# A change to a kernel

A Trainium2 kernel in Tile. Each change is traced through the code before it is run; then its result is given, and at the end why.

## The inputs

From the reference program:

~~~python
D_MODEL = 1024
BATCH = 1
SEQ = 512
DEPTH = 2
HEAD_DIM = 64
NSA_Q_HEADS = 6
NSA_KV_HEADS = 2
NSA_HPG = NSA_Q_HEADS // NSA_KV_HEADS
NSA_WIDTH = NSA_Q_HEADS * HEAD_DIM
N_BRANCH = 3
NSA_KV_COLS = N_BRANCH * 2 * NSA_KV_HEADS * HEAD_DIM
CMP_BLOCK = 32
CMP_STRIDE = 16
CMP_HIDDEN = 64
SEL_BLOCK = 64
SEL_TOP_N = 16
WINDOW = 512
FORCE_SCORE = 1.0e4
GLA_HEADS = 6
GLA_DK = 32
GLA_DV = 64
GLA_WIDTH = GLA_HEADS * GLA_DV
GLA_GATE_RANK = 16
GLA_GATE_NORM = 16.0
GLA_CHUNK = 64
POOL_WINDOWS = (2, 4, 8, 16)
POOL_GROUPS = 4
POOL_GROUP = 64
POOL_WIDTH = POOL_GROUPS * POOL_GROUP
MIX_WIDTH = NSA_WIDTH + GLA_WIDTH + POOL_WIDTH
SPLIT_SIZES = (NSA_WIDTH, NSA_KV_COLS, NSA_Q_HEADS * N_BRANCH,
               GLA_HEADS * GLA_DK, GLA_HEADS * GLA_DK, GLA_WIDTH, GLA_GATE_RANK, GLA_WIDTH,
               POOL_WIDTH)
P_IN = sum(SPLIT_SIZES)
D_FF = 4 * D_MODEL
ROPE_THETA = 500000.0
ROPE_DIM = HEAD_DIM // 4
Q_BLOCK = 128
SEL_Q_BLOCK = 32
LN_EPS = 1e-5
NA_QC = 16
def setup_inputs(seed=0):
    out = dict(first_inputs(seed))
    for name, value in second_inputs(seed + 1).items():
        if name != "x":
            out[name + "_2"] = value
    return out
def setup_inputs(seed=0):
    import zlib
    import numpy as np
    out = dict(_drawn_inputs(seed))
    spreads = {}
    factors = {'cmp_pos': 8.815,
     'gla_w_gate2': 2.931,
     'gla_b_gate': 8.0,
     'gla_norm_g': 22.282,
     'pool_scale': 25.904,
     'b_sink_2': 8.0}
    for name, (base, spread) in spreads.items():
        noise = np.random.default_rng([zlib.crc32(name.encode()), seed]).standard_normal(out[name].shape)
        drawn = base * np.exp(spread * noise) if base else spread * noise
        out[name] = __import__('jax').numpy.asarray(drawn.astype(out[name].dtype))
    for name, factor in factors.items():
        out[name] = (out[name] * factor).astype(out[name].dtype)
    return out
~~~

## The kernel

This version passes the check below. Parts that the changes do not touch are left out, as marked.

~~~python
from contextlib import ExitStack
import numpy as np
import concourse.bacc as _bacc
import concourse.bass as bass
import concourse.tile as _tile
from concourse import mybir
from concourse._compat import with_exitstack
from concourse.bass_utils import run_bass_kernel_spmd
F32 = mybir.dt.float32
F32R = mybir.dt.float32r
BF16 = mybir.dt.bfloat16
I32 = mybir.dt.int32
AF = mybir.ActivationFunctionType
OP = mybir.AluOpType
AX = mybir.AxisListType
PSUM = bass.MemoryType.PSUM
S, D = 512, 1024
NT = S // 128
KT = D // 128
ALPHA = 4 ** 0.25
NEG = -1e30
FF1, FF2 = 4096, 2816
P_IN = 2594
GLA0 = 1170
POOL_W = (2, 4, 8, 16)
RAW, WHL = 3, 4
XRAW, XWHL = 3, 2
RS1 = 1 + 3.2e-7
HP = 300
HPA = 100
OMM, SMM = 0, 0
HT, HF, HN = 1, 1, 5
AF_ = (0, 1, 4, 5)
AR = (0, 1, 2, 3)
HPB = 300
POPS = (1, 1, 2, 2)
POPB = 2
# ... lines 38 to 41 left out
    def rope(tok):
        ang = (tok.astype(f)[:, :, None] * inv).astype(f).astype(np.float64)
        c, s = np.cos(ang).astype(f), np.sin(ang).astype(f)
        return np.concatenate([c, c], -1), np.concatenate([-s, s], -1)
# ... lines 46 to 80 left out
def dap(x, off, dims):
    return bass.AP(tensor=x.tensor, offset=x.offset + off, ap=[list(d) for d in dims])
@with_exitstack
def tile_kernel(ctx: ExitStack, tc, a, out, stop=None):
    nc = tc.nc
    pe, act, dve, pool_e, sp = nc.tensor, nc.scalar, nc.vector, nc.gpsimd, nc.sync
    def mk(es, name, bufs, space=None):
        kw = {"space": space} if space else {}
        return es.enter_context(tc.tile_pool(name=name, bufs=bufs, **kw))
# ... lines 90 to 93 left out
    def open_extra():
        es = ExitStack()
        extra.extend((mk(es, "xraw", XRAW), mk(es, "xwhl", XWHL)))
        es.callback(extra.clear)
        return es
# ... lines 99 to 107 left out
    cst = cp.tile([128, 384], F32, name="cst")
    sp.dma_start(cst, a["c_cst"])
    ident = cst[:, 0:128]
# ... lines 111 to 115 left out
    def axt(name="ax", pool=None):
        if pool is None:
            turn[0] += 1
            pool = (ax, sx)[turn[0] % 2]
        return pool.tile([128, 512], F32, tag="ax", name=name)
    def mmt(name="mm"):
        return mm.tile([128, 512], F32, tag="mm", name=name)
    def split(h, l, src):
        act.copy(h, src)
        dve.tensor_tensor(l, src, h, OP.subtract)
    def unit(srcs, shape, gk=None):
# ... lines 127 to 132 left out
        raw = rp.tile([128, 1024], F32, tag="raw", name="raw")
# ... lines 134 to 140 left out
        wh = wp.tile([128, 1024], F32R, tag="wh", name="wh")[:, :2 * n]
        wl = wp.tile([128, 1024], F32R, tag="wl", name="wl")[:, :2 * n]
# ... lines 143 to 154 left out
        return (wh.rearrange("p (a b) -> p a b", a=2), wl.rearrange("p (a b) -> p a b", a=2))
    def mm3(ps, sh, sl, mh, ml, start, stop):
        pe.matmul(ps, sh, mh, start=start, stop=False)
        pe.matmul(ps, sl, mh, start=False, stop=False)
        pe.matmul(ps, sh, ml, start=False, stop=stop)
    def rsqrt(src, n, mul, eps):
        x = s_p.tile([128, n], F32, tag="rsx", name="rsx")
        dve.tensor_scalar(x, src, mul, eps, op0=OP.mult, op1=OP.add)
        return rsqrt_of(x, n)
    def rsqrt_of(x, n, post=1.0):
        y, b, xa, xb = (s_p.tile([128, n], F32, tag="rs" + i, name="rs" + i) for i in "ybpq")
# ... lines 166 to 177 left out
    def bcast_row(row_ap, n, tag="g"):
        t = g_p.tile([128, n], F32, tag=tag, name=tag)
        sp.dma_start(t, dap(row_ap, 0, [[0, 128], [1, n]]))
        return t
    gT = cp.tile([128, KT, 24], F32, name="gT")
    def load_gains():
        grow = t_p.tile([24, D], F32, tag="t4", name="grow")
        sp.dma_start(grow[0:16, :], a["norm_g_2"].rearrange("l n d -> (l n) d"))
        for i, nm in enumerate(("ln1_g", "ln1_b", "ln2_g", "ln2_b")):
            sp.dma_start(grow[16 + 2 * i:18 + 2 * i, :], a[nm])
        def turned():
            gps = axt()
            for k in range(KT):
                pe.transpose(gps[:, k * 24:(k + 1) * 24], grow[:, k * 128:(k + 1) * 128], ident[:24, :24])
            dve.tensor_copy(gT.rearrange("p k n -> p (k n)"), gps[:, :KT * 24])
        later.append(turned)
    def load_mask(dst, c0):
        for c in range(0, dst.shape[1], 512):
            n = min(512, dst.shape[1] - c)
            v = t_p.tile([128, 512], F32, tag="gv", name="mskf")[:, :n]
            sp.dma_start(v, a["c_msk"][:, c0 + c:c0 + c + n])
            dve.tensor_copy(dst[:, c:c + n], v)
    def xT_tiles(p):
        return (p.tile([128, KT, S], F32R, tag="xh", name="xh"),
                p.tile([128, KT, S], F32R, tag="xl", name="xl"))
    def part_T(src, t, xT, k0, n):
        ps = axt().rearrange("p (j c) -> p j c", j=4)[:, :n]
        for j in range(n):
            pe.transpose(ps[:, j, :], src[:, j * 128:(j + 1) * 128], ident)
        split(xT[0][:, k0:k0 + n, t * 128:(t + 1) * 128], xT[1][:, k0:k0 + n, t * 128:(t + 1) * 128], ps)
    def to_T(src, t, xT, gi=None, bi=None):
        for q in range(2):
# ... lines 210 to 214 left out
            if gi is not None:
                v = t_p.tile([128, 4, 128], F32, tag="gv", name="gv")
# ... lines 217 to 223 left out
    def nat_tok(x, k, t):
        return x[:, k, t * 128:(t + 1) * 128]
    def perm_tok(x, k, t):
        return x[:, k, t:S:4]
    def gemm_T(xT, wsrc, shape, cons, sel=nat_tok, nk=KT, gi=None, pre=None):
        n = int(np.prod(shape[1:]))
        pss = [mm.tile([128, 512], F32, tag="mm", name="mm") for _ in range(NT)]
# ... lines 231 to 241 left out
    def gemm_steps(xT, wsrc, shape, cons, gi=None):
        n = int(np.prod(shape[1:]))
        us, pss = {}, {}
        def step(hf, ku):
# ... lines 246 to 251 left out
            for t in (2 * hf, 2 * hf + 1):
# ... lines 253 to 256 left out
                if ku == KT // 2 - 1:
                    cons(t, pss[t][:, :n])
        return [lambda hf=hf, ku=ku: step(hf, ku) for hf in range(2) for ku in range(KT // 2)]
    def cols(w, c0, n, ld):
        return lambda ku: dap(w, ku * 256 * ld + c0, [[ld, 128], [128 * ld, 2], [1, n]])
    def down_group(*args, **kw):
        for step in down_steps(*args, **kw):
            step()
    def down_steps(hid, w, row0, first, last, init, done, gi=None, us=None):
        us = {} if us is None else us
        def get(cc, u):
            r = row0 + u * 256
            if (cc, r) not in us:
                us[cc, r] = unit(dap(w, r * D + cc * 512, [[D, 128], [128 * D, 2], [1, 512]]), (2, 512),
                                 None if gi is None else (gi, r // 128))
            return us[cc, r]
        order = [(t, cc) for t in range(NT) for cc in range(2)] if last else \
                [(t, cc) for cc in range(2) for t in range(NT)]
        def step(t, cc):
            ps = mm.tile([128, 512], F32, tag="mm", name="mm")
            for f, (hh, hl) in enumerate(hid):
                wh, wl = get(cc, f // 2)
                mm3(ps, hh[:, t * 128:(t + 1) * 128], hl[:, t * 128:(t + 1) * 128],
                    wh[:, f % 2], wl[:, f % 2], f == 0, f == len(hid) - 1)
            sl = slice(cc * 512, cc * 512 + 512)
            if first:
                init(t, cc, sl, ps)
            else:
                dve.tensor_tensor(acc[t][:, sl], acc[t][:, sl], ps, OP.add)
            if last and cc == 1:
                done(t)
        return [lambda t=t, cc=cc: step(t, cc) for t, cc in order]
    def tiles(C, k0, k1):
        return [(C[0][:, k, :], C[1][:, k, :]) for k in range(k0, k1)]
    acc = [None] * NT
    h = [None] * NT
    def new_acc(t):
        acc[t] = a_p.tile([128, D], F32, tag="acc", name="acc")
    def init_res(t, cc, sl, ps):
        if cc == 0:
            new_acc(t)
        dve.scalar_tensor_tensor(acc[t][:, sl], h[t][:, sl], ALPHA, ps, op0=OP.mult, op1=OP.add)
    def init_copy(t, cc, sl, ps):
        if cc == 0:
            new_acc(t)
        act.copy(acc[t][:, sl], ps)
    def layer_norm(t, xT, gi, bi, g_b, b_b):
        st = s_p.tile([128, 12], F32, tag="bn", name="bn")
        mv = s_p.tile([128, 2], F32, tag="mv", name="mv")
        for q in range(2):
            dve.bn_stats(st[:, q * 6:q * 6 + 6], acc[t][:, q * 512:(q + 1) * 512])
        dve.bn_aggr(mv, st)
        if xT is None:
            dve.scalar_tensor_tensor(h[t], acc[t], mv[:, 0:1], g_b, op0=OP.subtract, op1=OP.mult)
            r = rsqrt(mv[:, 1:2], 1, 1.0, 1e-5)
            dve.scalar_tensor_tensor(h[t], h[t], r, b_b, op0=OP.mult, op1=OP.add)
            return
        r = rsqrt(mv[:, 1:2], 1, 1.0, 1e-5)
        dve.tensor_scalar(h[t], acc[t], mv[:, 0:1], r, op0=OP.subtract, op1=OP.mult)
        to_T(h[t], t, xT, gi, bi)
        def rest():
            dve.tensor_tensor(h[t], h[t], g_b, OP.mult)
            dve.tensor_tensor(h[t], h[t], b_b, OP.add)
        later.append(rest)
    later = []
    def run_later():
        for f in later:
            f()
        later.clear()
    def rms(src, post=1.0):
        ss = s_p.tile([128, 2], F32, tag="ss", name="ss")
        for q in range(2):
            scr = t_p.tile([128, 512], BF16, tag="gv", name="scr")
            act.activation(scr, src[:, q * 512:(q + 1) * 512], AF.Square, scale=D ** -0.5, accum_out=ss[:, q:q + 1])
        x = s_p.tile([128, 1], F32, tag="rsx", name="rsx")
        dve.scalar_tensor_tensor(x, ss[:, 0:1], 1e-6, ss[:, 1:2], op0=OP.add, op1=OP.add)
        return rsqrt_of(x, 1, post)
    def rms_T(t, xT):
        r = rms(h[t])
        xn = acc[t]
        for q in range(2):
            mark["act"] = act.activation(xn[:, q * 512:(q + 1) * 512], h[t][:, q * 512:(q + 1) * 512], AF.Copy,
                                         scale=r)
        if t == HT:
            hold[:] = [()] * HF + [(mark["dve"].ins, mark["act"].ins)] * HN
        to_T(xn, t, xT)
    def rms_add(t, y, g_b, post):
        yg = t_p.tile([128, D], F32, tag="t4", name="yg")
        r = rms(y, post)
        for q in range(2):
            sl = slice(q * 512, q * 512 + 512)
            dve.tensor_tensor(yg[:, sl], y[:, sl], g_b[:, sl], OP.mult)
        for q in range(2):
            sl = slice(q * 512, q * 512 + 512)
            dve.scalar_tensor_tensor(h[t][:, sl], yg[:, sl], r, h[t][:, sl], op0=OP.mult, op1=OP.add)
    def finish():
        for t in range(NT):
            sp.dma_start(out[t * 128:(t + 1) * 128, :], h[t])
    def hid_slot(C, s, f):
        return C[0][:, s * 4 + f, :], C[1][:, s * 4 + f, :]
    def ffn1(l, xT, C, tmp_p, done):
        w = a["w_up"][l]
        def up(g, halves):
            pss = [mm.tile([128, 512], F32, tag="mm", name="mm") for _ in range(4)]
            us = [None] * 4
            for hf in range(halves):
                n = S // halves
                ts = slice(hf * n, hf * n + n)
                for ku in range(4):
                    if hf == 0:
# ... lines 367 to 369 left out
                    for f in range(4):
                        fs_ = slice(f * 128, f * 128 + 128)
                        for j in range(2):
                            k = ku * 2 + j
# ... lines 374 to 379 left out
            for f in range(4):
                rl = tmp_p.tile([128, S], F32, tag="rl", name="rl")
# ... lines 382 to 384 left out
                split(hh, hl, rl)
                hid.append((hh, hl))
            return hid
        def dn(g, hid):
            down_group(hid, a["w_down"][l], g * 512, g == 0, g == G - 1, init_res, done)
        G = FF1 // 512
        prev = None
        for g in range(G):
            cur = up(g, 2 if g == 0 else 1)
            run_later()
            if prev is not None:
                dn(g - 1, prev)
            prev = cur
        dn(G - 1, prev)
    def ffn2(l, e, xT, C, tmp_p, done, gi):
        w = a["ffn_wi_2"][l, e]
        ld = 2 * FF2
        def up(c, halves, g, f0):
            pss = [mm.tile([128, 512], F32, tag="mm", name="mm") for _ in range(4)]
            us = [None] * 4
            for hf in range(halves):
                n = S // halves
                ts = slice(hf * n, hf * n + n)
                for ku in range(4):
                    if hf == 0:
                        us[ku] = unit([dap(w, (ku * 256 + i * 128) * ld + c * 256,
                                           [[ld, 128], [FF2, 2], [1, 256]]) for i in range(2)], (2, 2, 256), (gi, 2 * ku))
                    wh, wl = us[ku]
                    for i, c0 in enumerate((0, 256, 128, 384)):
                        fs_ = slice(c0, c0 + 128)
                        for j in range(2):
                            k = ku * 2 + j
# ... lines 417 to 422 left out
            for f in range(2):
                sg = tmp_p.tile([128, S], F32, tag="rl", name="rl")
# ... lines 425 to 427 left out
                split(hh, hl, sg)
                hid.append((hh, hl))
            return hid
        groups = [[0], [1, 2], [3, 4], [5, 6], [7, 8], [9, 10]]
        def dn(g, hid):
            down_group(hid, a["ffn_wo_2"][l, e], groups[g][0] * 256, g == 0, g == len(groups) - 1,
                       init_copy, done)
        prev = None
        for g, cs in enumerate(groups):
            cur = []
            for c in cs:
                cur += up(c, 2 if c == 0 else 1, g, len(cur))
            if prev is not None:
                dn(g - 1, prev)
            prev = cur
        dn(len(groups) - 1, prev)
    def rope(x, tab, t, nh, p):
        c, s = tab
        t1 = p.tile([128, 12, 16], F32, tag="rp1", name="rp1")[:, :nh]
        t2 = p.tile([128, 12, 16], F32, tag="rp2", name="rp2")[:, :nh]
        cb = c[:, t:t + 1, :].to_broadcast([128, nh, 16])
        sb = s[:, t:t + 1, :]
        dve.tensor_tensor(t1, x[:, :, 0:16], cb, OP.mult)
        dve.tensor_tensor(t2[:, :, 0:8], x[:, :, 8:16], sb[:, :, 0:8].to_broadcast([128, nh, 8]), OP.mult)
        dve.tensor_tensor(t2[:, :, 8:16], x[:, :, 0:8], sb[:, :, 8:16].to_broadcast([128, nh, 8]), OP.mult)
        dve.tensor_tensor(x[:, :, 0:16], t1, t2, OP.add)
    def headT(src):
        ps = axt()
        for t in range(NT):
            pe.transpose(ps[:64, t * 128:(t + 1) * 128], src(t), ident)
        return ps[:64]
    def stack_q(p, src, q=None, **kw):
        ps = headT(src)
        if q is None:
            q = p.tile([128, S], F32R, **kw)
        act.copy(q[0:64], ps)
        dve.tensor_tensor(q[64:128], ps, q[0:64], OP.subtract)
        return q
    def stack_k(p, src, nm, **kw):
        ps = headT(src)
        kh = p.tile([128, S], F32R, name=nm + "h", **{k: v + "h" for k, v in kw.items()})
        kl = p.tile([128, S], F32R, name=nm + "l", **{k: v + "l" for k, v in kw.items()})
        for x in (0, 64):
            act.copy(kh[x:x + 64], ps)
            dve.tensor_tensor(kl[x:x + 64], ps, kh[0:64], OP.subtract)
        return kh, kl
    def scores(ps, q, k, qs, ks):
        pe.matmul(ps, q[:, qs], k[0][:, ks], start=True, stop=False)
        pe.matmul(ps, q[:, qs], k[1][:, ks], start=False, stop=True)
    def softmax_pt(s_list, m, p_p, sc=0.125, tpool=None, width=512):
        nm = s_p.tile([128, 1], F32, tag="nm", name="nm")
        dve.tensor_scalar(nm, m, -sc, None, op0=OP.mult)
        blocks = []
        for i, s in enumerate(s_list):
            n = s.shape[-1]
            pr = p_p.tile([128, width], F32, tag="P", name="P")[:, :n]
            act.activation(pr, s, AF.Exp, bias=nm, scale=sc)
            tp = axt("tp", tpool)
            for b in range(n // 128):
                pe.transpose(tp[:, b * 128:(b + 1) * 128], pr[:, b * 128:(b + 1) * 128], ident)
            pt = p_p.tile([128, width], F32, tag="PT", name="PT")[:, :n]
            (act.copy if i % 2 == 0 else dve.tensor_copy)(pt, tp[:, :n])
            blocks += [pt[:, b * 128:(b + 1) * 128] for b in range(n // 128)]
        return blocks, nm
    def mixer1(l, xT, done, pre):
        ms = ExitStack()
# ... lines 494 to 501 left out
        nq = mp.tile([128, NT, 6, 64], F32, name="nq")
        nk0 = mp.tile([128, NT, 384], F32, name="nk0")
        nkw = mp.tile([128, NT, 128], F32, name="nkw")
        gat = mp.tile([128, NT, 18], F32, name="gat")
        v65 = mp.tile([128, NT, 2, 2, 65], F32, name="v65")
        msk = mp.tile([128, 512], BF16, name="msk")
        G = gp.tile([128, NT, 1424], F32, name="G")
        def up(c0, n, pre=None):
            gemm_T(xT, cols(w, GLA0 + c0, n, P_IN), (2, n), lambda t, ps: act.copy(G[:, t, c0:c0 + n], ps), pre=pre)
            run_later()
        up(0, 512, pre)
# ... lines 513 to 515 left out
        cg = gp.tile([128, 452], F32, name="cg")
        sp.dma_start(cg, a["c_gla"][:, 0:452])
        pb = []
        for e in range(2):
            x = t_p.tile([128, D], F32, tag="t4", name="pb")[:, :576]
            sp.dma_start(x, a["c_gla"][:, 580 + 576 * e:1156 + 576 * e])
            pb.append(x.rearrange("p (g c) -> p g c", g=4))
        cmpm = mp.tile([128, NT, 32], F32, name="cmpm")
        sp.dma_start(cmpm.rearrange("p t n -> p (t n)"), a["c_gla"][:, 452:580])
# ... lines 525 to 527 left out
        w2b = gp.tile([17, 192], F32, name="w2b")
        sp.dma_start(w2b[0:16, :], a["gla_w_gate2"][l])
        sp.dma_start(w2b[16:17, :], a["gla_b_gate"][l:l + 1])
        wpl = gp.tile([128, 2, 128], F32, name="wpl")
# ... lines 532 to 535 left out
        gb = g_p.tile([128, D], F32, tag="g", name="gb")
# ... lines 537 to 543 left out
        for gp2 in range(2):
# ... lines 545 to 552 left out
            pT = t_p.tile([128, 4, 128], F32, tag="gv", name="pT").rearrange("p a b -> p (a b)")
# ... lines 554 to 562 left out
        lrT = t_p.tile([128, D], F32, tag="t4", name="lrT")[:17, :S]
        pool_e.memset(lrT, 1.0)
        act.copy(lrT[0:16, :], tp[:16, :])
        gkk = gp.tile([128, NT, 192], F32, name="gkk")
        mn = gp.tile([128, NT, 192], F32, name="mn")
# ... lines 568 to 577 left out
        ke = gp.tile([128, NT, 192], F32, name="ke")
# ... lines 579 to 592 left out
        dec = gp.tile([96, NT, 2, 2], F32, name="dec")
# ... lines 594 to 600 left out
        qdT = gp.tile([96, 2, S], F32, name="qdT")
# ... lines 602 to 612 left out
        aTs = [gp.tile([128, 3, 128], F32, name=f"aT{i}") for i in range(3)]
# ... lines 614 to 616 left out
        osq = gp.tile([128, NT, 6], F32, name="osq")
        for t in range(NT):
# ... lines 619 to 636 left out
            for c in range(2):
# ... lines 638 to 649 left out
                dsm = t_p.tile([128, 2, 256], F32, tag="gv", name="dsm")[:96, :, :192]
# ... lines 651 to 653 left out
                else:
                    ns = gt.tile([96, 2, 192], F32, tag="st", name="st")
# ... lines 656 to 659 left out
            sq = t_p.tile([128, D], F32, tag="t4", name="osq2")[:, :384]
# ... lines 661 to 668 left out
        def c_q(t, ps):
            act.copy(nq[:, t].rearrange("p h d -> p (h d)"), ps)
            rope(nq[:, t], rope_nat, t, 6, mp)
        def c_k0(t, ps):
            act.copy(nk0[:, t], ps)
            rope(nk0[:, t, 0:128].rearrange("p (g d) -> p g d", g=2), rope_nat, t, 2, mp)
            rope(nk0[:, t, 256:384].rearrange("p (g d) -> p g d", g=2), rope_nat, t, 2, mp)
        def c_v(t, ps):
            act.copy(nkw[:, t], ps[:, 128:256])
            rope(nkw[:, t].rearrange("p (g d) -> p g d", g=2), rope_nat, t, 2, mp)
            act.copy(v65[:, t, 0, :, 0:64], ps[:, 0:128].rearrange("p (g d) -> p g d", g=2))
            act.copy(v65[:, t, 1, :, 0:64], ps[:, 256:384].rearrange("p (g d) -> p g d", g=2))
            act.copy(gat[:, t], ps[:, 384:402])
# ... lines 682 to 685 left out
        ns = ExitStack()
        npl = mk(ns, "nsa", 1)
        pp_ = mk(ns, "nsp", 3)
        p2_ = mk(ns, "nsq", 2)
        om = nq.rearrange("p t h d -> p t (h d)")
        w1 = []
        for v in range(2):
            x = t_p.tile([128, D], F32, tag="t4", name="w1").rearrange("p (i c) -> p i c", i=16)
            sp.dma_start(x, a["cmp_w1"][l, v].rearrange("(i p) c -> p i c", p=128))
            w1.append(x)
        w2 = npl.tile([64, 2, 64], F32, name="w2")
        sp.dma_start(w2, a["cmp_w2"][l].rearrange("v p c -> p v c"))
        cpos = npl.tile([64, 2, 64], F32, name="cpos")
        for v in range(2):
            sp.dma_start(cpos[:, v, :], a["cmp_pos"][l].rearrange("v n d -> (v n) d"))
        tp = axt()
        pe.transpose(tp[:, :64], cpos.rearrange("p x d -> p (x d)"), ident[:64, :64])
        posT = npl.tile([128, 2, 16], F32, name="posT")
        tpv = tp[:, :64].rearrange("p (v i x) -> p v i x", v=2, i=16)
# ... lines 705 to 707 left out
        for v in range(2):
            k2 = g_p.tile([128, D], F32, tag="g", name="k2").rearrange("p (g c) -> p g c", g=2)
            for g in range(2):
                ps = axt()
                for t in range(NT):
                    pe.transpose(ps[:64, t * 128:(t + 1) * 128],
                                 nk0[:, t, v * 128 + g * 64:v * 128 + g * 64 + 64], ident)
                act.copy(k2[0:64, g, :], ps[0:64, :])
                dve.tensor_copy(k2[64:128, g, 0:S - 1], ps[0:64, 1:S])
            hp = axt()
            for i in range(16):
                pe.matmul(hp[:64, 0:62], w1[v][:, i], k2[:, :, 2 * i:2 * i + 481:16], start=i == 0, stop=i == 15)
            for i in range(16):
                pe.matmul(hp[:64, 62:63], w1[v][:, i], posT[:, v, i:i + 1], start=i == 0, stop=i == 15)
            pc = npl.tile([64, 1], F32, name=f"pc{v}")
            dve.tensor_copy(pc, hp[:64, 62:63])
            x = npl.tile([64, 2, 32], F32, name=f"gx{v}")
            th = npl.tile([64, 2, 32], F32, name=f"gt{v}")
            pool_e.memset(x, 0.0)
            dve.tensor_scalar(x[:, :, 0:31], hp[:64, 0:62].rearrange("p (g n) -> p g n", g=2), pc, None, op0=OP.add)
            xf, tf = x.rearrange("p g n -> p (g n)"), th.rearrange("p g n -> p (g n)")
            dve.tensor_tensor(tf, xf, xf, OP.mult)
# ... lines 730 to 733 left out
            dve.tensor_tensor(x, x, th, OP.mult)
            kv2.append(x)
        kcp = axt()
        kch = npl.tile([128, 64], F32R, name="kch")
        kcl = npl.tile([128, 64], F32R, name="kcl")
        w2d = npl.tile([64, 2, 64], F32, name="w2d")
# ... lines 740 to 743 left out
        split(kch, kcl, kcp[:, :64])
        vcb = npl.tile([96, 2, 3, 65], F32, name="vcb")
        pool_e.memset(vcb, 0.0)
        vrep = npl.tile([64, 2, 3, 32], F32, name="vrep")
        for x in range(3):
            dve.tensor_copy(vrep[:, :, x, :], kv2[1])
        vcp = axt()
        for g in range(2):
            pe.matmul(vcp[:96, g * 64:(g + 1) * 64], vrep[:, g].rearrange("p x n -> p (x n)"), w2[:, 1],
                      start=True, stop=True)
        for x in range(3):
            r = slice(32 * x, 32 * x + 32)
            act.copy(vcb[r, :, x, 0:64], vcp[r, 0:128].rearrange("p (g d) -> p g d", g=2))
            pool_e.memset(vcb[r, :, x, 64:65], 1.0)
        def kst(b, x, o):
            return [stack_k(npl, lambda t, g=g: x[:, t, o + g * 64:o + g * 64 + 64], f"k{b}{g}") for g in range(2)]
        qT = [stack_q(npl, lambda t, g=g, x=x: nq[:, t, g * 3 + x], name=f"q{g}{x}") for g in range(2) for x in range(3)]
        kT = [kst(0, nk0, 256)]
        def gate(t, br):
            return gat[:, t].rearrange("p (h b) -> p h b", b=3)[:, :, br]
        def combine(t, br, op):
            ov = op[:, :390].rearrange("p (h d) -> p h d", h=6)
            dn = s_p.tile([128, 6], F32, tag="dn", name="dn")
            dve.tensor_scalar(dn, ov[:, :, 64], 1e-30, None, op0=OP.max)
            dve.reciprocal(dn, dn)
            if br:
                dve.tensor_tensor(dn, dn, gate(t, br), OP.mult)
            fb = dn[:, :, None].to_broadcast([128, 6, 64])
            mo = om[:, t].rearrange("p (h d) -> p h d", h=6)
            if br == 0:
                dve.tensor_tensor(mo, ov[:, :, 0:64], fb, OP.mult)
            else:
                tm = p2_.tile([128, 6, 64], F32, tag="cmb", name="cmb")
                dve.tensor_tensor(tm, ov[:, :, 0:64], fb, OP.mult)
                dve.tensor_tensor(mo, mo, tm, OP.add)
        for u in range(2):
            sps = axt().rearrange("p (h n) -> p h n", n=32)[:, :12]
            for v in range(2):
                t = 2 * u + v
                for hd in range(6):
                    g = hd // 3
                    scores(sps[:, v * 6 + hd, :], qT[hd], (kch, kcl), slice(t * 128, (t + 1) * 128),
                           slice(g * 32, g * 32 + 32))
            sc = t_p.tile([128, D], F32, tag="t4", name="sc")[:, :384].rearrange("p (h n) -> p h n", n=32)
            for v in range(2):
# ... lines 789 to 791 left out
            mx = s_p.tile([128, 12], F32, tag="mx6", name="mx6")
            dve.tensor_reduce(mx, sc, AX.X, OP.max)
            dve.tensor_scalar(mx, mx, NEG * 0.1, None, op0=OP.max)
            dve.tensor_tensor(sc, sc, mx[:, :, None].to_broadcast([128, 12, 32]), OP.subtract)
            act.activation(sc, sc, AF.Exp, scale=0.125)
            tp = axt()
            for i in range(4):
                pe.transpose(tp[:96, i * 128:(i + 1) * 128], sc[:, 3 * i:3 * i + 3].rearrange("p h n -> p (h n)"),
                             ident)
            pc = t_p.tile([128, 4, 128], F32, tag="gv", name="pcT")[:96]
            act.copy(pc.rearrange("p g c -> p (g c)"), tp[:96, :])
# ... lines 803 to 816 left out
        fill = down_steps(tiles(xT, 4, KT), a["w_out"][l], 512, True, False, init_res, None)
        kT.append(kst(1, nkw, 0))
        for t in range(NT):
            mo = om[:, t].rearrange("p (h d) -> p h d", h=6)
            dve.tensor_tensor(mo, mo, gate(t, 0)[:, :, None].to_broadcast([128, 6, 64]), OP.mult)
        last = down_steps(tiles(xT, 0, 4), a["w_out"][l], 0, False, True, None, done)
        for t in range(NT):
            tsl = slice(t * 128, (t + 1) * 128)
            nb = t + 1
            for br in range(2):
                with tc.high_priority(offset=HP):
                    op = mmt("o")
                    nh = (3, 2, 1, 1)[t]
                    for h0 in range(0, 6, nh):
                        n = nb * 128
                        sps = axt("s", sx)
                        m = s_p.tile([128, nh], F32, tag="m", name="m")
                        for i in range(nh):
                            si = sps[:, i * n:(i + 1) * n]
                            scores(si, qT[h0 + i], kT[br][(h0 + i) // 3], tsl, slice(0, n))
                            dve.tensor_tensor_reduce(si, si, msk[:, 512 - n:], 1.0, -3e38, OP.add, OP.max, m[:, i:i + 1])
                        nm = s_p.tile([128, nh], F32, tag="nm", name="nm")
                        dve.tensor_scalar(nm, m, -0.125, None, op0=OP.mult)
                        pr = pp_.tile([128, 512], F32, tag="P", name="P")
                        for i in range(nh):
                            act.activation(pr[:, i * n:(i + 1) * n], sps[:, i * n:(i + 1) * n], AF.Exp,
                                           bias=nm[:, i:i + 1], scale=0.125)
                        tp = axt("tp", ax)
                        for b in range(nh * nb):
                            pe.transpose(tp[:, b * 128:(b + 1) * 128], pr[:, b * 128:(b + 1) * 128], ident)
                        pt = pp_.tile([128, 512], F32, tag="PT", name="PT")
                        act.copy(pt[:, :nh * n], tp[:, :nh * n])
# ... lines 849 to 864 left out
    def mixer_a(xT, gi, done):
        ms = ExitStack()
        mp = mk(ms, "amx", 1)
        ap_ = mk(ms, "ap", 2)
        w = a["a_wqkv_2"][0]
        ld = 4608
        v65 = mp.tile([128, 3, NT, 8, 65], F32, name="av65")
        for g in range(3):
            pool_e.memset(v65[:, g, :, :, 64:65], 1.0)
        msk = mp.tile([128, 772], BF16, name="amsk")
        load_mask(msk, 896)
        for t in range(NT):
            new_acc(t)
        ob = list(acc)
        def init_same(t, cc, sl, ps):
            act.copy(acc[t][:, sl], ps)
        def mix_T(x, src):
            ps = axt()
            for r_ in range(NT):
                pe.transpose(ps[:, r_ * 128:(r_ + 1) * 128], src(r_), ident)
            split(xT[0][:, x, :].rearrange("p (s r) -> p r s", r=4), xT[1][:, x, :].rearrange("p (s r) -> p r s", r=4),
                  ps.rearrange("p (r s) -> p r s", r=4))
        def c_kg0(t, ps):
            k = ob[t][:, 512:1024]
            act.copy(k, ps)
            rope(k.rearrange("p (h d) -> p h d", h=8), rope_nat, t, 8, mp)
        gemm_T(xT, cols(w, 1536, 512, ld), (2, 512), c_kg0, gi=gi)
        for g in range(3):
            gemm_T(xT, cols(w, 3072 + 512 * g, 512, ld), (2, 512),
                   lambda t, ps, g=g: act.copy(v65[:, g, t, :, 0:64], ps.rearrange("p (h d) -> p h d", h=8)),
                   sel=nat_tok if g == 0 else perm_tok, gi=gi)
        for hp in range(4):
            q3 = mp.tile([128, NT, 3, 128], F32, tag="q3", name="q3")
            k2 = mp.tile([128, NT, 2, 128], F32, tag="k2", name="k2")
            def c_q3(t, ps, q3=q3):
                act.copy(q3[:, t], ps.rearrange("p (g c) -> p g c", g=3))
                rope(q3[:, t].rearrange("p g (h d) -> p (g h) d", h=2), rope_perm, t, 6, mp)
            def c_k2(t, ps, k2=k2):
                act.copy(k2[:, t], ps.rearrange("p (g c) -> p g c", g=2))
                rope(k2[:, t].rearrange("p g (h d) -> p (g h) d", h=2), rope_perm, t, 4, mp)
            def seg(c0, ng):
                return lambda ku: [dap(w, (ku * 256 + i * 128) * ld + c0, [[ld, 128], [512, ng], [1, 128]])
                                   for i in range(2)]
            gemm_T(xT, seg(hp * 128, 3), (2, 3, 128), c_q3, sel=perm_tok, gi=gi)
            gemm_T(xT, seg(2048 + hp * 128, 2), (2, 2, 128), c_k2, sel=perm_tok, gi=gi)
            def T4(src):
                ps = axt()
                for t in range(NT):
                    pe.transpose(ps[:, t * 128:(t + 1) * 128], src(t), ident)
                return ps
            def plain(ps, nm, e):
                x = mp.tile([128, S], F32, tag=nm, name=nm)
                e(x, ps)
                return x
            q0 = [stack_q(ap_, lambda t, x=x: q3[:, t, 0, x * 64:x * 64 + 64], tag="aq", name="aq") for x in range(2)]
            k0 = [stack_k(ap_, lambda t, x=x: ob[t][:, 512 + hp * 128 + x * 64:576 + hp * 128 + x * 64], "ak", tag="ak")
                  for x in range(2)]
            qg = [plain(T4(lambda t, g=g: q3[:, t, g]), f"qg{g}", act.copy) for g in (1, 2)]
            kg = [plain(T4(lambda t, g=g: k2[:, t, g]), f"kg{g}", dve.tensor_copy) for g in (0, 1)]
            alone = hp == 3
            if alone:
                ol = mp.tile([128, NT, 128], F32, name="ol")
                for x in range(3):
                    mix_T(x, lambda r_, x=x: ob[r_][:, x * 128:(x + 1) * 128])
                wo, us = a["a_wo_2"][0], {}
                fill = down_steps(tiles(xT, 0, 2), wo, 0, True, False, init_same, None, us=us)
                fill = [fill[i] for i in AF_]
            for r_ in range(NT):
                if alone:
                    if fill and r_ in AR:
                        fill.pop(0)()
                with tc.high_priority(offset=HPA):
                    tsl = slice(r_ * 128, r_ * 128 + 128)
                    op = mmt("o") if alone and OMM else axt("o", ax)
                    for x in range(2):
                        hd = hp * 2 + x
                        rr = slice(64 * x, 64 * x + 64)
                        s0 = mmt() if alone and SMM else axt("s", sx)
                        scores(s0, q0[x], k0[x], tsl, slice(0, S))
                        s1 = axt("s", sx)[:, :256]
                        for g in range(2):
                            pe.matmul(s1[:, g * 128:(g + 1) * 128], qg[g][rr, tsl], kg[g][rr, tsl],
                                      start=True, stop=True)
                        m0 = s_p.tile([128, 1], F32, tag="m0", name="m0")
                        m = s_p.tile([128, 1], F32, tag="m", name="m")
                        dve.tensor_tensor_reduce(s0, s0, msk[:, 3 - r_:515 - r_], 1.0, -3e38, OP.add, OP.max, m0)
                        dve.tensor_tensor_reduce(s1, s1, msk[:, 516:772], 1.0, m0, OP.add, OP.max, m)
                        pts, _ = softmax_pt([s0, s1], m, ap_, tpool=ax)
                        vs = [v65[:, 0, j, hd, :] for j in range(NT)] + [v65[:, 1, r_, hd, :], v65[:, 2, r_, hd, :]]
                        for j in range(6):
                            pe.matmul(op[:, x * 65:x * 65 + 65], pts[j], vs[j], start=j == 0, stop=j == 5)
                    dn = s_p.tile([128, 2], F32, tag="dn", name="dn")
                    ov = op[:, :130].rearrange("p (h d) -> p h d", h=2)
                    dve.reciprocal(dn, ov[:, :, 64])
                    dst = ol[:, r_] if alone else ob[r_][:, hp * 128:(hp + 1) * 128]
                    dve.tensor_tensor(dst.rearrange("p (h d) -> p h d", h=2), ov[:, :, 0:64],
                                      dn[:, :, None].to_broadcast([128, 2, 64]), OP.mult)
        mix_T(3, lambda r_: ol[:, r_])
        late = down_steps(tiles(xT, 2, 4), wo, 256, False, True, None, done, us=us)[:4]
        late += down_steps(tiles(xT, 0, 4), wo, 0, True, True, init_same, done, us=us)[4:]
# ... lines 965 to 967 left out
    def mixer_b(xT, gi, C, done):
        ms = ExitStack()
        mp = mk(ms, "bmx", 1)
        bp = mk(ms, "bp", 3)
        bk = mk(ms, "bks", 2)
        w = a["b_wqkv_2"][0]
        ld = 1536
        v65 = mp.tile([128, NT, 4, 65], F32, name="bv65")
        pool_e.memset(v65[:, :, :, 64:65], 1.0)
        msk = mp.tile([128, 384], BF16, name="bmsk")
        load_mask(msk, 512)
        snk = mp.tile([128, 16], F32, name="snk")
        sp.dma_start(snk, dap(a["b_sink_2"], 0, [[0, 128], [1, 16]]))
        snk8 = mp.tile([128, 16], F32, name="snk8")
        dve.tensor_scalar(snk8, snk, 8.0, None, op0=OP.mult)
        kk = t_p.tile([128, D], F32, tag="t4", name="bk").rearrange("p (t c) -> p t c", t=NT)
        def c_kv(t, ps):
            act.copy(kk[:, t], ps[:, 0:256])
            act.copy(v65[:, t, :, 0:64], ps[:, 256:512].rearrange("p (h d) -> p h d", h=4))
            rope(kk[:, t].rearrange("p (h d) -> p h d", h=4), rope_nat, t, 4, mp)
        gemm_T(xT, cols(w, 1024, 512, ld), (2, 512), c_kv, gi=gi)
        qs = [mp.tile([128, NT, 2, 4, 64], F32, name=f"bq{kp}") for kp in range(2)]
        def c_q(t, ps, qq):
            act.copy(qq[:, t].rearrange("p y x d -> p (y x d)"), ps)
            rope(qq[:, t].rearrange("p y x d -> p (y x) d"), rope_nat, t, 8, mp)
        gemm_T(xT, cols(w, 0, 512, ld), (2, 512), lambda t, ps: c_q(t, ps, qs[0]), gi=gi)
        fill = gemm_steps(xT, cols(w, 512, 512, ld), (2, 512), lambda t, ps: c_q(t, ps, qs[1]), gi=gi)
        for kp in range(2):
            qq = qs[kp]
            with tc.high_priority(offset=HPB):
                kT = [stack_k(bk, lambda t, y=y: kk[:, t, (2 * kp + y) * 64:(2 * kp + y) * 64 + 64], "bk", tag="bk")
                      for y in range(2)]
                qT = [[stack_q(None, lambda t, y=y, x=x: qq[:, t, y, x], C[y][:, kp * 4 + x, :]) for y in range(2)]
                      for x in range(4)]
            for i in range(16):
                if True:
                    x, t = (i // 4, i % 4) if kp == 0 else (i % 4, i // 4)
                    with tc.high_priority(offset=HPB):
                        tsl = slice(t * 128, (t + 1) * 128)
                        j0, j1 = max(0, t - 1), min(NT - 1, t + 1)
                        nb = j1 - j0 + 1
                        mo = 128 * (j0 - t + 1)
                        op = mmt("o")
                        es = s_p.tile([128, 2], F32, tag="es", name="es")
                        for y in range(2):
                            hd = (2 * kp + y) * 4 + x
                            sps = axt("s", sx)[:, :nb * 128]
                            ks = slice(j0 * 128, (j1 + 1) * 128)
                            scores(sps, qT[x][y], kT[y], tsl, ks)
                            m = s_p.tile([128, 1], F32, tag="m", name="m")
                            dve.tensor_tensor_reduce(sps, sps, msk[:, mo:mo + nb * 128], 1.0, snk8[:, hd:hd + 1],
                                                     OP.add, OP.max, m)
                            pts, nm = softmax_pt([sps], m, bp, tpool=ax, width=384)
                            act.activation(es[:, y:y + 1], snk[:, hd:hd + 1], AF.Exp, bias=nm)
                            for j in range(nb):
                                pe.matmul(op[:, y * 65:y * 65 + 65], pts[j], v65[:, j0 + j, 2 * kp + y, :],
                                          start=j == 0, stop=j == nb - 1)
                        ov = op[:, :130].rearrange("p (y d) -> p y d", y=2)
                        dn = s_p.tile([128, 2], F32, tag="dn", name="dn")
                        dve.tensor_tensor(dn, ov[:, :, 64], es, OP.add)
                        dve.reciprocal(dn, dn)
                        dve.tensor_tensor(qq[:, t, :, x], ov[:, :, 0:64], dn[:, :, None].to_broadcast([128, 2, 64]),
                                          OP.mult)
                    if kp == 1 and x == 3:
                        with tc.high_priority(offset=HPB):
                            part_T(qq[:, t].rearrange("p y x d -> p (y x d)"), t, C, 4, 4)
                    if i % 2:
                        for _ in range(1 if kp == 0 else POPB):
                            if fill:
                                fill.pop(0)()
            if kp == 0:
                for t in range(NT):
                    part_T(qq[:, t].rearrange("p y x d -> p (y x d)"), t, C, 0, 4)
                fill = down_steps(tiles(C, 0, 4), a["b_wo_2"][0], 0, True, False, init_copy, None)
                last = down_steps(tiles(C, 4, KT), a["b_wo_2"][0], 512, False, True, None, done)
# ... lines 1043 to 1045 left out
    def ple(l, cur, nxt):
        ps_ = ExitStack()
        ep = mk(ps_, "ple", 1)
        pt = t_p.tile([128, D], F32, tag="t4", name="pt").rearrange("p (t c) -> p t c", t=NT)
        sp.dma_start(pt, a["p_2"][l, 0].rearrange("(t p) c -> p t c", p=128))
        pT = (ep.tile([128, 2, S], F32R, name="pTh"), ep.tile([128, 2, S], F32R, name="pTl"))
        for k in range(2):
            ps = axt()
            for t in range(NT):
                pe.transpose(ps[:, t * 128:(t + 1) * 128], pt[:, t, k * 128:(k + 1) * 128], ident)
            split(pT[0][:, k, :], pT[1][:, k, :], ps)
        g_b = bcast_row(a["norm_g_2"][l, 7], D)
        eu = []
        w = a["ple_gate_2"][l]
        down_group(tiles(cur, 0, 4), w, 0, True, False, init_copy, None, 8 * l + 6)
        gate = down_steps(tiles(cur, 4, KT), w, 512, False, True, None, lambda t: None, 8 * l + 6)
        for i, f in enumerate(gate):
            t, cc = divmod(i, 2)
            if len(eu) <= cc:
                eu.append(unit(cols(a["ple_proj_2"][l], cc * 512, 512, D)(0), (2, 512)))
            wh, wl = eu[cc]
            ps = mmt()
# ... lines 1068 to 1073 left out
            if cc == 1:
                rms_add(t, acc[t], g_b, 1.0)
                if nxt is not None:
                    rms_T(t, nxt)
                else:
                    for q in range(2):
                        sl = slice(q * 512, q * 512 + 512)
                        sp.dma_start(out[t * 128:(t + 1) * 128, sl], h[t][:, sl])
        ps_.close()
    CA = xT_tiles(x_p)
    for t in range(NT):
        h[t] = h_p.tile([128, D], F32, tag="h", name="h")
        if t == 0:
            sp.dma_start(h[t], a["x"][0, t * 128:(t + 1) * 128, :])
    def first(t):
        if t == 0:
            for u in range(1, NT):
                sp.dma_start(h[u], a["x"][0, u * 128:(u + 1) * 128, :])
        to_T(h[t], t, CA)
    def open_C():
        cs, es = ExitStack(), ExitStack()
        C = xT_tiles(mk(cs, "xT2", 1))
        es.enter_context(open_extra())
        return cs, es, C, mk(es, "ftmp", 2)
    for l in range(2):
        gbs = []
        def done0(t):
            if not gbs:
                gbs.extend((bcast_row(a["ln1_g"][l], D), bcast_row(a["ln1_b"][l], D)))
            layer_norm(t, CA, 16 + l, 18 + l, *gbs)
# ... lines 1104 to 1106 left out
        def done(t):
            layer_norm(t, CA if l == 0 else None, 20 + l, 22 + l, g_b2, b_b2)
            if l == 1:
                rms_T(t, CA)
# ... lines 1111 to 1121 left out
    def done01(t):
        rms_add(t, acc[t], g_b1, 0.5)
        rms_T(t, CA)
# ... lines 1125 to 1130 left out
    def done02(t):
        rms_add(t, acc[t], g_b3, 1.0)
        rms_T(t, CA)
# ... lines 1134 to 1136 left out
    def done03(t):
        rms_add(t, acc[t], g_b5, 0.5)
        rms_T(t, CA)
# ... lines 1140 to 1142 left out
    def done11(t):
        rms_add(t, acc[t], g_b11, 0.5)
        rms_T(t, CB)
# ... lines 1146 to 1151 left out
    def done12(t):
        rms_add(t, acc[t], g_b13, 1.0)
        rms_T(t, CB)
# ... lines 1155 to 1159 left out
    def done13(t):
        rms_add(t, acc[t], g_b15, 0.5)
        rms_T(t, CB)
# ... lines 1163 to 1166 left out
_NAMES = ("x", "w_in", "cmp_pos", "cmp_w1", "cmp_w2", "gla_w_gate2", "gla_b_gate", "gla_norm_g", "pool_w",
# ... lines 1168 to 1170 left out
def kernel(x, w_in, cmp_pos, cmp_w1, cmp_w2, gla_w_gate2, gla_b_gate, gla_norm_g, pool_w, pool_scale,
# ... lines 1172 to 1178 left out
    aps = {n: nc.dram_tensor(n, v.shape, mybir.dt.from_np(v.dtype), kind="ExternalInput").ap()
           for n, v in ins.items()}
    o = nc.dram_tensor("out_0_dram", (1, S, D), F32, kind="ExternalOutput").ap()
# ... lines 1182 to 1188 left out
~~~

## The check

Each version is built for the chip and then run in the instruction-level simulator with its race detector on. The run must end, and the outputs must be finite and agree with the reference within bounds. A version can fail by a data race, a semaphore race, a deadlock, NaN or inf, wrong values, a read of memory that it has not written, or a refusal by the build. The simulator fills memory that was never written with NaN and refuses most reads of bytes that still belong to an earlier tile. Tile gives a tile its slot at its first write; tiles of one tag take their slots in the order in which the code first writes them, while other ready work may be reordered; a deadlock over slots is found when the kernel is built.

## Change 1, to the kernel above

~~~diff
--- before.py
+++ after.py
@@ -343,9 +343,7 @@
     def rms_add(t, y, g_b, post):
         yg = t_p.tile([128, D], F32, tag="t4", name="yg")
         r = rms(y, post)
-        for q in range(2):
-            sl = slice(q * 512, q * 512 + 512)
-            dve.tensor_tensor(yg[:, sl], y[:, sl], g_b[:, sl], OP.mult)
+        dve.tensor_tensor(yg, y, g_b, OP.mult)
         for q in range(2):
             sl = slice(q * 512, q * 512 + 512)
             dve.scalar_tensor_tensor(h[t][:, sl], yg[:, sl], r, h[t][:, sl], op0=OP.mult, op1=OP.add)
@@ -454,23 +452,29 @@
     def headT(src):
         ps = axt()
         for t in range(NT):
-            pe.transpose(ps[:64, t * 128:(t + 1) * 128], src(t), ident)
-        return ps[:64]
-    def stack_q(p, src, q=None, **kw):
+            pe.transpose(ps[:, t * 128:(t + 1) * 128], src(t), ident)
+        return ps
+    def stack_q(src, tile):
         ps = headT(src)
-        if q is None:
-            q = p.tile([128, S], F32R, **kw)
-        act.copy(q[0:64], ps)
-        dve.tensor_tensor(q[64:128], ps, q[0:64], OP.subtract)
-        return q
-    def stack_k(p, src, nm, **kw):
+        qs = []
+        for x in range(2):
+            q = tile(x)
+            a, b = slice(64 * x, 64 * x + 64), slice(64 - 64 * x, 128 - 64 * x)
+            act.copy(q[a], ps[a])
+            dve.tensor_tensor(q[b], ps[a], q[a], OP.subtract)
+            qs.append(q)
+        return qs
+    def stack_k(src, tile):
         ps = headT(src)
-        kh = p.tile([128, S], F32R, name=nm + "h", **{k: v + "h" for k, v in kw.items()})
-        kl = p.tile([128, S], F32R, name=nm + "l", **{k: v + "l" for k, v in kw.items()})
-        for x in (0, 64):
-            act.copy(kh[x:x + 64], ps)
-            dve.tensor_tensor(kl[x:x + 64], ps, kh[0:64], OP.subtract)
-        return kh, kl
+        ks = []
+        for x in range(2):
+            kh, kl = tile(x, "h"), tile(x, "l")
+            a = slice(64 * x, 64 * x + 64)
+            for y in (64 * x, 64 - 64 * x):
+                act.copy(kh[y:y + 64], ps[a])
+                dve.tensor_tensor(kl[y:y + 64], ps[a], kh[a], OP.subtract)
+            ks.append((kh, kl))
+        return ks
     def scores(ps, q, k, qs, ks):
         pe.matmul(ps, q[:, qs], k[0][:, ks], start=True, stop=False)
         pe.matmul(ps, q[:, qs], k[1][:, ks], start=False, stop=True)
@@ -756,8 +760,12 @@
             act.copy(vcb[r, :, x, 0:64], vcp[r, 0:128].rearrange("p (g d) -> p g d", g=2))
             pool_e.memset(vcb[r, :, x, 64:65], 1.0)
         def kst(b, x, o):
-            return [stack_k(npl, lambda t, g=g: x[:, t, o + g * 64:o + g * 64 + 64], f"k{b}{g}") for g in range(2)]
-        qT = [stack_q(npl, lambda t, g=g, x=x: nq[:, t, g * 3 + x], name=f"q{g}{x}") for g in range(2) for x in range(3)]
+            return stack_k(lambda t: x[:, t, o:o + 128],
+                           lambda g, part: npl.tile([128, S], F32R, name=f"k{b}{g}{part}"))
+        qT = []
+        for i in range(0, 6, 2):
+            qT += stack_q(lambda t: nq[:, t, i:i + 2].rearrange("p h d -> p (h d)"),
+                          lambda x: npl.tile([128, S], F32R, name=f"q{i + x}"))
         kT = [kst(0, nk0, 256)]
         def gate(t, br):
             return gat[:, t].rearrange("p (h b) -> p h b", b=3)[:, :, br]
@@ -916,9 +924,9 @@
                 x = mp.tile([128, S], F32, tag=nm, name=nm)
                 e(x, ps)
                 return x
-            q0 = [stack_q(ap_, lambda t, x=x: q3[:, t, 0, x * 64:x * 64 + 64], tag="aq", name="aq") for x in range(2)]
-            k0 = [stack_k(ap_, lambda t, x=x: ob[t][:, 512 + hp * 128 + x * 64:576 + hp * 128 + x * 64], "ak", tag="ak")
-                  for x in range(2)]
+            q0 = stack_q(lambda t: q3[:, t, 0], lambda x: ap_.tile([128, S], F32R, tag="aq", name="aq"))
+            k0 = stack_k(lambda t: ob[t][:, 512 + hp * 128:640 + hp * 128],
+                         lambda x, part: ap_.tile([128, S], F32R, tag="ak" + part, name="ak"))
             qg = [plain(T4(lambda t, g=g: q3[:, t, g]), f"qg{g}", act.copy) for g in (1, 2)]
             kg = [plain(T4(lambda t, g=g: k2[:, t, g]), f"kg{g}", dve.tensor_copy) for g in (0, 1)]
             alone = hp == 3
@@ -995,10 +1003,15 @@
         for kp in range(2):
             qq = qs[kp]
             with tc.high_priority(offset=HPB):
-                kT = [stack_k(bk, lambda t, y=y: kk[:, t, (2 * kp + y) * 64:(2 * kp + y) * 64 + 64], "bk", tag="bk")
-                      for y in range(2)]
-                qT = [[stack_q(None, lambda t, y=y, x=x: qq[:, t, y, x], C[y][:, kp * 4 + x, :]) for y in range(2)]
-                      for x in range(4)]
+                kT = stack_k(lambda t: kk[:, t, kp * 128:kp * 128 + 128],
+                             lambda x, part: bk.tile([128, S], F32R, tag="bk" + part, name="bk"))
+                qT = [[None, None] for _ in range(4)]
+                for x in (0, 2):
+                    for y in range(2):
+                        for z, q in enumerate(stack_q(
+                                lambda t: qq[:, t, y, x:x + 2].rearrange("p x d -> p (x d)"),
+                                lambda z: C[y][:, kp * 4 + x + z, :])):
+                            qT[x + z][y] = q
             for i in range(16):
                 if True:
                     x, t = (i // 4, i % 4) if kp == 0 else (i % 4, i // 4)
~~~

### Trace

1. Inventory in diff order.
- `rms_add`: two 512-column multiplies into `yg` become one 1024-column multiply (tag `t4`, SBUF).
- `headT`: transposes fill all 128 partitions of one `ax`-tag PSUM bank instead of 64.
- `stack_q`: one bank gives two q tiles; the high/low halves swap for x=1.
- `stack_k`: one bank gives two (kh, kl) pairs.
- `mixer1`: `kst` and `qT` use the pair form, names `k{b}{g}{part}` and `q{i + x}`, pool `npl`.
- `mixer_a`: `q0`, `k0`, tags `aq`, `akh`, `akl`.
- `mixer_b`: `kT` with tags `bkh`, `bkl`; `qT` in slices of `C[y]`.

2. `rms_add`. `dve.tensor_tensor(yg, y, g_b, OP.mult)`: `yg` is [128, 1024] F32, `y` is `acc[t]` in every printed caller, allocated [128, D], and `g_b` comes from `bcast_row(..., D)`, also [128, 1024]. All three are SBUF operands starting at partition 0, so both inputs are in one quadrant. The later `scalar_tensor_tensor` reads halves of `yg`, both written. `rms_T` overwrites `acc[t]` only after this read, a WAR dependency that Tile tracks. Closed.

3. `headT` shapes. The source must be [128 tokens, 128 columns].
- `nq[:, t, i:i+2]` is [128, 2, 64]; d is contiguous and h steps 64, so it merges to 128.
- `x[:, t, o:o + 128]`: for `nk0`, o=256 gives 256:384 of 384; for `nkw`, o=0 gives 0:128 of 128.
- `q3[:, t, 0]` is 128 wide.
- `ob[t][:, 512 + hp * 128:640 + hp * 128]` at hp=3 is 896:1024 of 1024.
- `kk[:, t, kp * 128:kp * 128 + 128]` at kp=1 is 128:256 of 256.
- `qq[:, t, y, x:x + 2]` at x=2 gives 2:4 of 4.
Output `ps[:, t*128:(t+1)*128]` with t=0..3 covers 512 fp32, or 2048 bytes, exactly one bank. The transpose puts column c on partition c, so head 0 lies on 0–63 and head 1 on 64–127. Every partition read later is written here.

4. `stack_q`, x=0: a=0:64, b=64:128. `act.copy(q[a], ps[a])` writes the rounded value on 0–63, then `q[b] = ps[a] - q[a]` writes the residue on 64–127. x=1: a=64:128, b=slice(0, 64). High goes to 64–127, low to 0–63. Each q is completely written. The DVE inputs are one PSUM and one SBUF operand, both starting at the same partition (0, then 64). Only one input is from PSUM, as the Trainium skill's PSUM page demands, and there is no pair of SBUF inputs in different quadrants. The output is on a different half, which the passing `q[64:128]` form also writes from inputs at 0; here the direction is mirrored, again at a start of 0 or 64 with 64 partitions. Dim 0 still steps one row, as the SBUF page requires.

5. Does the swapped order of q alter the scores? `scores` contracts all 128 partitions: q·kh + q·kl. With kh and kl each holding identical copies in both halves, the sum is (high+low)·(kh+kl) whichever half holds high. That moves the question to k.

6. `stack_k`, x=0: y takes 0, 64. y=0: kh[0:64] from ps[0:64], kl[0:64] = ps[0:64] − kh[0:64]. y=64: kh[64:128] from ps[0:64], kl[64:128] from the same difference. x=1: y takes 64, 0. y=64 first: kh[64:128] = ps[64:128], so `kh[a]` exists before the first subtraction; then y=0 copies ps[64:128] to kh[0:64] and kl[0:64] reads kh[64:128], already written. Had the order been (0, 64), an unwritten half would have been read; `for y in (64 * x, 64 - 64 * x)` closes this. Both copies are equal.

7. Compressed keys `kch`, `kcl` also meet swapped q tiles (qT[1], qT[3], qT[5]). Are their halves equal? The filling of `w2d` ([64, 2, 64]) is in lines left out. The old q already needed high·k and low·k with the same k on both halves, so a correct passing result means duplicated halves; `split(kch, kcl, kcp[:, :64])` treats both alike. The swap is neutral up to summation order.

8. Head order. `mixer1`: i=0,2,4 gives qT indices 0..5, the same as g*3+x. Names q0..q5 are distinct, as are k00h..k11l, and none matches the printed `npl` names, so the bufs=1 pool still holds one tile per name. `mixer_a`: hd=hp*2+x takes q0[x], k0[x]: columns hp*128+x*64, correct. `mixer_b`: stack_q returns z=0,1 for x+z, stored in `qT[x + z][y]`, from `qq[:, t, y, x+z]`, into `C[y][:, kp*4+x+z, :]`. kT[y] is column (2kp+y)*64. All unchanged.

9. Closures and shadowing. The lambdas read i, x, y, kp late, but `stack_q` and `stack_k` call them before returning, inside the same trip. The local `a` in them shadows the input dictionary only inside those bodies, neither of which uses it as a dictionary. `lambda z` has its own z; `q` in the enumerate loop is not needed elsewhere.

10. Slots. In `mixer_a` two q tiles per hp use tag `aq` (bufs 2); `akh` and `akl` get two each per hp. For hp=1 the first write waits for hp=0's scores, whose reads do not depend on hp=1. `bks` has bufs 2, with the same pairs for kp=0 and kp=1. In a pair both tiles are live, and two slots hold them. No SBUF footprint grows.

11. PSUM slots. One `ax` bank is held through two tiles' worth of ACT/DVE work, then released; no other `ax` tile is needed for that work. Each layer of `mixer1` makes 3+2=5 `headT` calls instead of 6+4=10, so the alternation `turn[0] % 2` flips afterwards. Could a place needing two live tiles then land on a smaller pool? The sizes of `ax` and `sx` and parts of the GLA code are left out. Printed `axt()` users evacuate their bank without holding a second one, except `op = axt("o", ax)`, whose pool is explicit. No printed line makes the flip matter.

12. Overwrites in C. At kp=1, `part_T(..., t, C, 4, 4)` writes columns of token block t in slots 4–7 after x==3, when all scores for that t have been issued; the new AP halves are accesses of the same tiles, tracked by Tile. kp=0 uses slots 0–3, and its `part_T` calls follow the loop. `qs[1]` is filled by 8 steps, popped by the 8 odd i of kp=0, before kp=1's `headT` reads it in code order.

13. ACT and DVE both read the bank `ps`. Tile serializes same-bank pairs of two engines, so no collision follows; the full-height bank adds no untracked access.

14. Weighing. No fault was found. The riskiest new access is kl[64:128] = ps[64:128] − kh[64:128] for x=1, closed by the y order in step 6; the remaining doubt is the parity flip over left-out PSUM lines. The forecast is that the version builds and agrees with the reference.

Verdict before the run: it passes the check (chance of passing: 90 in 100).

### Result

The version passed the check.

## Why change 1 passed

A near version read memory that it had not written, or went out of bounds:

~~~text
RuntimeError: Attempt to read data for sbuf tensor k01h_1512 (id: 193) accessed memory that's potentially conflicting with
  - G_120 (line 512, id: 24)
  - cg_317 (line 520, id: 39)
~~~

From that version to this one:

~~~diff
--- before.py
+++ after.py
@@ -471,5 +471,5 @@
             kh, kl = tile(x, "h"), tile(x, "l")
             a = slice(64 * x, 64 * x + 64)
-            for y in (0, 64):
+            for y in (64 * x, 64 - 64 * x):
                 act.copy(kh[y:y + 64], ps[a])
                 dve.tensor_tensor(kl[y:y + 64], ps[a], kh[a], OP.subtract)
~~~

The place most easily broken is `stack_k` at x=1. There `a` is 64:128, and each `kl` write subtracts `kh[a]`, so `kh[64:128]` must be copied first. `for y in (64 * x, 64 - 64 * x)` gives 64, then 0: `act.copy(kh[y:y + 64], ps[a])` fills `kh[64:128]`, `kl[64:128]` reads it, and the y=0 pass fills the other halves from the same difference. At x=0 the order is 0, 64 and `a` is 0:64.

The near version used `(0, 64)` for both. At x=1 it copied into `kh[0:64]` and then read `kh[64:128]`, which nothing had yet written. The message names `k01h`, which is b=0, g=1, part "h": the high tile of the second pair of the first `kst` call. It reports bytes that conflict with `G` and `cg`, evidently earlier tiles at that place. The deciding rule is from the message and the check: for most reads, a tile's bytes must be written under that tile before they are read.

The old `stack_k` always read `kh[0:64]` after the x=0 copy had written it, and that protected the passing kernel. The swapped q halves are harmless, because `kh` and `kl` hold equal halves and `scores` sums over all 128 partitions.

The trace in hindsight. The forecast was right. Step 6 decided it: it ran y=64 before y=0 at x=1 and named the unwritten half that the order (0, 64) would read, which is exactly the near version's failure. Step 11 is false in one detail: `op = axt("o", ax)` is not the only printed case that holds a second bank, since `s0` and `s1` in `mixer_a` are both live and both come from `sx`. Their pools are explicit too, so the parity flip does not touch them. Step 7 inferred the halves of `kch` and `kcl` from the old kernel's correctness, since the fill of `w2d` is left out. Step 11 left the parity flip open over left-out lines and pool sizes; the pass settles both for the simulator. A chip run of either version is not run.

To carry over. When a helper is generalised from a fixed source half to a variable one, run its inner loop for every value and check that the half read back is the one written first.
